# A change to a kernel

A Trainium2 kernel in Tile. Each change is traced through the code before it is run; then its result is given, and at the end why.

## The inputs

From the reference program:

~~~python
D_MODEL = 1024
BATCH = 1
SEQ = 1024
DEPTH = 2
GRID_W = 64
CTX_LEN = 256
N_MIXERS = 4
EPS = 1e-6
ROPE_THETA = 10000.0
Q_BLOCK = 128
FNET_GROUPS = 8
FNET_GROUP_DIM = D_MODEL // FNET_GROUPS
DIFF_HEAD_DIM = 64
DIFF_HEADS = D_MODEL // (2 * DIFF_HEAD_DIM)
HGRN_EXPAND = 128
HGRN_HEADS = D_MODEL // HGRN_EXPAND
HGRN_HEAD_V = D_MODEL // HGRN_HEADS
HGRN_FORGET_DIM = HGRN_HEADS * HGRN_EXPAND
HGRN_CHUNK = 64
GQA_HEAD_DIM = 128
GQA_Q_HEADS = D_MODEL // GQA_HEAD_DIM
GQA_KV_HEADS = 2
GQA_GROUP = GQA_Q_HEADS // GQA_KV_HEADS
D_FF = -(-8 * D_MODEL // (3 * 256)) * 256
N_FNET_LAYERS = len(range(0, DEPTH, N_MIXERS))
N_DIFF_LAYERS = len(range(1, DEPTH, N_MIXERS))
N_HGRN_LAYERS = len(range(2, DEPTH, N_MIXERS))
N_GQA_LAYERS = len(range(3, DEPTH, N_MIXERS))
kernel_name = 'hybrid_interleaved_dit_trunk'
_drawn_inputs = setup_inputs
def setup_inputs(seed: int = 0) -> dict:
    key = jax.random.key(seed)
    ks = iter(jax.random.split(key, 32))
    D = D_MODEL
    def nrm(shape, scale):
        return jax.random.normal(next(ks), shape, jnp.float32) * scale
    def gain(shape):
        return 1.0 + nrm(shape, 0.05)
    return {
        'x': nrm((BATCH, SEQ, D), 1.0),
        'c': nrm((BATCH, D), 1.0),
        'ctx': nrm((BATCH, CTX_LEN, D), 1.0),
        'c_ctx': nrm((D,), 1.0),
        'w_ada': nrm((DEPTH, D, 6 * D), 0.5 * D ** -0.5),
        'b_ada': nrm((DEPTH, 6 * D), 0.02),
        'norm_gain': gain((DEPTH, 2, D)),
        'ffn_w_in': nrm((DEPTH, D, 2 * D_FF), D ** -0.5),
        'ffn_w_out': nrm((DEPTH, D_FF, D), D_FF ** -0.5),
        'fnet_w_out': nrm((N_FNET_LAYERS, D, D), D ** -0.5),
        'fnet_b_out': nrm((N_FNET_LAYERS, D), 0.02),
        'diff_w_in': nrm((N_DIFF_LAYERS, D, 3 * D), D ** -0.5),
        'diff_q_gain': gain((N_DIFF_LAYERS, 2, DIFF_HEAD_DIM)),
        'diff_k_gain': gain((N_DIFF_LAYERS, 2, DIFF_HEAD_DIM)),
        'diff_lambda': nrm((N_DIFF_LAYERS, 4, DIFF_HEAD_DIM), 0.1),
        'diff_subln_gain': gain((N_DIFF_LAYERS, 2 * DIFF_HEAD_DIM)),
        'diff_w_out': nrm((N_DIFF_LAYERS, D, D), D ** -0.5),
        'hgrn_w_in': nrm((N_HGRN_LAYERS, D, 5 * D), D ** -0.5),
        'hgrn_lower_bound': nrm((2, DEPTH, HGRN_FORGET_DIM), 1.0),
        'hgrn_norm_gain': gain((N_HGRN_LAYERS, HGRN_HEAD_V)),
        'hgrn_w_out': nrm((N_HGRN_LAYERS, D, D), D ** -0.5),
        'gqa_w_in': nrm((N_GQA_LAYERS, D, (GQA_Q_HEADS + 2 * GQA_KV_HEADS) * GQA_HEAD_DIM), D ** -0.5),
        'gqa_q_gain': gain((N_GQA_LAYERS, GQA_HEAD_DIM)),
        'gqa_k_gain': gain((N_GQA_LAYERS, GQA_HEAD_DIM)),
        'gqa_w_out': nrm((N_GQA_LAYERS, D, D), D ** -0.5),
    }
def setup_inputs(seed=0):
    import zlib
    import numpy as np
    out = dict(_drawn_inputs(seed))
    spreads = {}
    factors = {'fnet_b_out': 8.0,
     'diff_q_gain': 8.0,
     'diff_k_gain': 8.0,
     'diff_lambda': 4.231,
     'diff_subln_gain': 5.649}
    for name, (base, spread) in spreads.items():
        noise = np.random.default_rng([zlib.crc32(name.encode()), seed]).standard_normal(out[name].shape)
        drawn = base * np.exp(spread * noise) if base else spread * noise
        out[name] = __import__('jax').numpy.asarray(drawn.astype(out[name].dtype))
    for name, factor in factors.items():
        out[name] = (out[name] * factor).astype(out[name].dtype)
    return out
~~~

## The kernel

This version passes the check below. Parts that the changes do not touch are left out, as marked.

~~~python
import math
from contextlib import ExitStack
import numpy as np
import concourse.bass as bass
import concourse.tile as tile
from concourse import mybir
from concourse.masks import make_identity
F32 = mybir.dt.float32
F32R = mybir.dt.float32r
BF16 = mybir.dt.bfloat16
I32 = mybir.dt.int32
AF = mybir.ActivationFunctionType
ALU = mybir.AluOpType
AX = mybir.AxisListType
PSUM = bass.MemoryType.PSUM
DRAM = bass.MemoryType.DRAM
P = 128
D = 1024
NC = D // P
L = 1024
LC = 256
T = L + LC
# ... lines 23 to 28 left out
TGS = [(0, 512, 0), (512, 512, 0), (1024, 256, 1)]
def trunk(tc, a, dbg=None, stop=99):
    nc = tc.nc
    V, S, G, PE = nc.vector, nc.scalar, nc.gpsimd, nc.tensor
    es = ExitStack()
    cst = es.enter_context(tc.tile_pool(name="cst", bufs=1))
    dram = es.enter_context(tc.tile_pool(name="scratch", bufs=1, space=DRAM))
    def r32(ap):
        return ap.bitcast(F32)
    def mm3(out, wh, wl, mh, ml, start, stop):
        PE.matmul(out, wh, mh, start=start, stop=False)
        PE.matmul(out, wh, ml, start=False, stop=False)
        PE.matmul(out, wl, mh, start=False, stop=stop)
    def split(hl, src, lo_eng=None):
        S.activation(out=hl[:, 0], in_=src, func=AF.Copy)
        (lo_eng or V).tensor_tensor(out=hl[:, 1], in0=src, in1=r32(hl[:, 0]), op=ALU.subtract)
    def rsqrt_ops(y, v, t, steps=3):
        yi = y.bitcast(I32)
        V.tensor_scalar(yi, v.bitcast(I32), 1, None, op0=ALU.logical_shift_right)
        yield
        V.tensor_scalar(yi, yi, -1, 0x5F3759DF, op0=ALU.mult, op1=ALU.add)
        yield
        for _ in range(steps):
            V.tensor_tensor(out=t, in0=y, in1=y, op=ALU.mult)
            yield
            V.scalar_tensor_tensor(out=t, in0=t, scalar=-0.5, in1=v, op0=ALU.mult, op1=ALU.mult)
            yield
            V.scalar_tensor_tensor(out=y, in0=t, scalar=1.5, in1=y, op0=ALU.add, op1=ALU.mult)
            yield
    def run(*gens):
        gens = list(gens)
        while gens:
            for g in list(gens):
                try:
                    next(g)
# ... lines 64 to 67 left out
    pend = []
    def later(n, fn):
        pend.append([n, fn])
    def tick(n=1):
        for _ in range(n):
            due = []
            for p in pend:
                p[0] -= 1
                if p[0] <= 0:
                    due.append(p)
            for p in due:
                pend.remove(p)
                p[1]()
    def flush():
        while pend:
            tick()
    ident = cst.tile([P, P], F32, name="ident")
    make_identity(nc, ident)
    identr = cst.tile([P, P], F32R, name="identr")
    V.tensor_copy(identr, ident)
    ones = cst.tile([P, P], F32, name="ones")
    V.memset(ones, 1.0)
    main = ExitStack()
    ps = main.enter_context(tc.tile_pool(name="ps", bufs=8, space=PSUM, reuse_waits="tile"))
    wp = main.enter_context(tc.tile_pool(name="wp", bufs=8))
    sp = main.enter_context(tc.tile_pool(name="sp", bufs=4))
    up = main.enter_context(tc.tile_pool(name="up", bufs=1))
    turn = [0]
    def unit(k, dtype=F32R):
        return up.tile([P, 2, 512], dtype, name=f"un{k}", bufs=1)
    def bank():
# ... lines 99 to 105 stand in the diff
    def u2():
        return up.tile([P, 2, 256], F32R, name="u2", bufs=10)
    def s2():
        return sp.tile([P, 512], F32, name="s2", bufs=4)
    def whl():
        return wp.tile([P, 2, 512], F32R, name="whl", bufs=8)
    def wbig(name):
        return wp.tile([P, 1024], F32, name=name, tag="whl", bufs=8)
    def wload(src, lo_eng=None):
        raw = wp.tile([P, 512], F32, name="raw", bufs=3)
        if len(src.shape) == 3:
            nc.sync.dma_start(raw.rearrange("p (a b) -> p a b", a=src.shape[1]), src)
# ... lines 118 to 120 left out
        split(w, raw, lo_eng)
# ... lines 122 to 125 left out
    fm = ph1.enter_context(tc.tile_pool(name="fm", bufs=1, side="right"))
    mo = fm.tile([P, 2, 4, 512], F32R, name="mo")
    me = fm.tile([P, 2, 2, 512], F32R, name="me")
    mc = fm.tile([P, 2, 2, 256], F32R, name="mc")
    cs = cst.tile([P, 2, P], F32, name="cs")
    PAIRS = (0, 2, 1, 3)
    xs_ = {}
    for n, i in enumerate(PAIRS):
# ... lines 134 to 136 left out
        G.dma_start(mo[:, :, i], a["dfto"][:, i * P:(i + 1) * P, :].rearrange("s p k -> p s k"))
        if n % 2:
            j = n // 2
            G.dma_start(me[:, :, j], a["dfte"][:, j * P:(j + 1) * P, :].rearrange("s p k -> p s k"))
    rows1 = fm.tile([112, P], F32, name="rows1")
    rows2 = fm.tile([41, P], F32, name="rows2")
# ... lines 143 to 149 left out
    cond = cst.tile([P, NC, 2], F32, name="cond")
    bada = [vec[:, 16:64], vec[:, 64:112]]
    gain = [[vec[:, 112 + 16 * l + 8 * m:120 + 16 * l + 8 * m] for m in range(2)] for l in range(2)]
    fnet_b = vec[:, 144:152]
    subln = vec[:, 152:153]
    mods = [cst.tile([P, 2, 48], F32, name=f"mods{l}") for l in range(2)]
    def vectors():
        pv = bank()
        PE.transpose(out=pv[:, 0:112], in_=rows1, identity=ident[:112, :112])
        PE.transpose(out=pv[:, 112:153], in_=rows2, identity=ident[:41, :41])
        V.tensor_copy(vec, pv[:, 0:153])
        S.activation(out=cond[:, :, 0], in_=vec[:, 0:8], func=AF.Silu)
        S.activation(out=cond[:, :, 1], in_=vec[:, 8:16], func=AF.Silu)
    def ada_pe(l, half):
        pp = bank(), bank()
        n = 0
        for ch in range(NC):
            for q in range(2):
                w = wp.tile([P, 512], F32, name="wada", tag="raw" if n % 5 < 3 else "araw", bufs=3 if n % 5 < 3 else 2)
                n += 1
                c0 = half * 1024 + q * 512
                nc.sync.dma_start(w, a["w_ada"][l, ch * P:(ch + 1) * P, c0:c0 + 512])
                PE.matmul(pp[q][0:2, :], cond[:, ch, :], w, start=ch == 0, stop=ch == NC - 1)
                yield
        ms = [s2() for _ in range(2)]
        for q in range(2):
            V.tensor_copy(ms[q][0:2, :], pp[q][0:2, :])
        yield
        pt = bank()
        for k in range(8):
            PE.transpose(out=pt[:, 2 * k:2 * k + 2], in_=ms[k // 4][0:2, (k % 4) * P:(k % 4 + 1) * P], identity=ident[0:2, 0:2])
        V.tensor_tensor(out=mods[l][:, :, half * 8:half * 8 + 8], in0=pt[:, 0:16].rearrange("p (k c) -> p c k", c=2),
                        in1=bada[l][:, half * 8:half * 8 + 8].unsqueeze(1).broadcast_to([P, 2, 8]), op=ALU.add)
    def ada_steps(l, blk, conds, dve, wbuf=None, abuf=None, ahead=1, lag=2):
        accs = {c: abuf(c) if abuf else wp.tile([P, 512], F32, name=f"acc{c}", bufs=1) for c in conds}
        ws = {}
        def araw(name):
            return wp.tile([P, 512], F32, name=name, tag="araw", bufs=2)
        def load(ch):
            if ch < NC:
# ... lines 190 to 203 stand in the diff
            load(ch + ahead)
            yield None
            w = ws[ch]
            for c in conds:
                sc = cond[:, ch, c:c + 1]
                if ch == 0:
                    S.activation(out=accs[c], in_=w, func=AF.Copy, scale=sc)
                elif c in dve:
                    V.scalar_tensor_tensor(out=accs[c], in0=w, scalar=sc, in1=accs[c], op0=ALU.mult, op1=ALU.add)
                else:
                    pr = araw("prod") if wbuf else w if c == conds[-1] else wp.tile([P, 512], F32, name="prod", bufs=1)
                    S.activation(out=pr, in_=w, func=AF.Copy, scale=sc)
                    G.tensor_tensor(out=accs[c], in0=accs[c], in1=pr, op=ALU.add)
        if abuf:
# ... lines 218 to 222 left out
    def ada_chain(l, blks, dve=(), done=None):
        late = []
        def finish():
            blk, fin = late.pop()
            fin()
            if done:
                done(blk)
        for blk, conds, *kw in blks:
            n = 0
            for fin in ada_steps(l, blk, conds, dve, **(kw[0] if kw else {})):
                if fin:
                    late.append((blk, fin))
                    break
                n += 1
                if late and n == 5:
                    finish()
                yield True
            else:
                if done:
                    done(blk)
        while late:
            for _ in range(3):
                yield True
            finish()
    def pump(g, n):
        for _ in range(n):
            if next(g, "end") == "end":
                return
    def mod(l, c, kind):
        return mods[l][:, c, kind * 8:kind * 8 + 8]
    def amul(l, c, which):
        t = cst.tile([P, NC], F32, name=f"amul{l}{c}{which}")
        V.scalar_tensor_tensor(out=t, in0=mod(l, c, 1 + 3 * which), scalar=1.0, in1=gain[l][which],
                               op0=ALU.add, op1=ALU.mult)
        return t
    fds = {dh: [unit(8 * dh + k) for k in range(8)] for dh in range(2)}
    xcs = []
    for i in range(2):
        x = unit(16 + i, F32).rearrange("p s d -> p (s d)")
        nc.sync.dma_start(x, xc[i * P:(i + 1) * P, :])
        xcs.append(x)
# ... lines 264 to 280 left out
    def fold(i, dh):
        xa, xb = (xs_[i, h][:, dh * 512:(dh + 1) * 512] for h in range(2))
        r = rs[f"x{i}"][:, 1]
        S.activation(out=xb, in_=xb, func=AF.Copy, scale=r[:, 1:2])
        V.tensor_scalar(xa, xa, r[:, 0:1], None, op0=ALU.mult)
        yield
        f = s2()
        V.tensor_tensor(out=f, in0=xa, in1=xb, op=ALU.subtract)
        yield
        fo[i, dh] = fds[dh][i]
        S.activation(out=fo[i, dh][:, 0], in_=f, func=AF.Copy)
        G.tensor_tensor(out=xa, in0=xa, in1=xb, op=ALU.add)
        yield
        V.tensor_tensor(out=fo[i, dh][:, 1], in0=f, in1=r32(fo[i, dh][:, 0]), op=ALU.subtract)
        yield
        if i >= 2:
# ... lines 297 to 299 left out
            for m, op in enumerate((ALU.add, ALU.subtract)):
                f = s2()
                G.tensor_tensor(out=f, in0=x0, in1=xa, op=op)
                fs.append(f)
            for m in range(2):
                u = fe[m, j, dh] = fds[dh][4 + 2 * j + m]
                S.activation(out=u[:, 0], in_=fs[m], func=AF.Copy)
                V.tensor_tensor(out=u[:, 1], in0=fs[m], in1=r32(u[:, 0]), op=ALU.subtract)
                yield
    uo, ue = {}, {}
    def odd_mm(pt, i, dc):
        u = fo[i, dc // 4]
        dsl = slice((dc % 4) * P, (dc % 4 + 1) * P)
        mm3(pt, u[:, 0, dsl], u[:, 1, dsl], mo[:, 0, i], mo[:, 1, i], i == PAIRS[0], i == PAIRS[-1])
    def even_mm(dc):
        pt = bank()
        dsl = slice((dc % 4) * P, (dc % 4 + 1) * P)
        for m in range(2):
            msl = slice(m * 256, (m + 1) * 256)
            for j in range(2):
                u = fe[m, j, dc // 4]
                mm3(pt[:, msl], u[:, 0, dsl], u[:, 1, dsl], me[:, 0, j, msl], me[:, 1, j, msl], j == 0, j == 1)
        return pt
    def uslot(dc, e):
        return unit((18, 19, 20, 0, 1, 2, 3, 4)[2 * dc + e]) if dc < 4 else whl()
    def even_evac(dc, pt):
        u = ue[dc] = uslot(dc, 1)
        p3 = pt.rearrange("p (m k) -> p m k", m=2)
        hl = [u[:, s].rearrange("p (k m) -> p m k", m=2) for s in range(2)]
        S.activation(out=hl[0], in_=p3, func=AF.Copy)
        V.tensor_tensor(out=hl[1], in0=p3, in1=r32(hl[0]), op=ALU.subtract)
    def odd_evac(dc, pt):
        uo[dc] = uslot(dc, 0)
        split(uo[dc], pt)
    ada_sc = ada_pe(0, 1)
    half = []
    def own_buf(k):
        if not half:
            for u in (2, 3, 4, 16, 17):
# ... lines 339 to 346 stand in the diff
    run(rstd_ops(f"x{PAIRS[0]}"))
    for n, i in enumerate(PAIRS):
        run(fold(i, 0))
        if n == 0:
            pts = {dc: bank() for dc in range(4)}
        if n == 3:
            vectors()
            pump(ada_sc, 16)
        for dc in range(4):
            odd_mm(pts[dc], i, dc)
        if n < 3:
            nx = PAIRS[n + 1]
            squares([xs_[nx, h] for h in range(2)], f"x{nx}")
            run(rstd_ops(f"x{nx}"), fold(i, 1))
        else:
            run(fold(i, 1))
    for dc in range(4):
# ... lines 364 to 370 stand in the diff
            odd_mm(pt, i, dc)
        odd_evac(dc, pt)
        even_evac(dc, even_mm(dc))
        if dc == 4:
            pump(ada_sc, 1)
        if dc == 5:
            pump(ada_sc, 1)
            A1.extend(amul(0, c, 0) for c in range(2))
        if dc == 6:
            squares(xcs, "c")
            run(rstd_ops("c"))
    fc = {}
    for dq in range(4):
        for i in range(2):
            dsl = slice(dq * 256, (dq + 1) * 256)
            hl = fc[i, dq] = u2()
            r = rs["c"][:, 1, i:i + 1]
            S.activation(out=hl[:, 0], in_=xcs[i][:, dsl], func=AF.Copy, scale=r)
            V.scalar_tensor_tensor(out=hl[:, 1], in0=xcs[i][:, dsl], scalar=r, in1=r32(hl[:, 0]),
# ... lines 390 to 395 stand in the diff
            f = fc[i, dc // 2]
# ... lines 397 to 449 stand in the diff
        for j in range(n // P):
            x = wbig("xr")
            nc.sync.dma_start(x, (xc if c else xl)[(0 if c else t0) + j * P:(0 if c else t0) + (j + 1) * P, :])
            xs.append(x)
        return xs
# ... lines 455 to 465 stand in the diff
            for c in range(2):
                A2[c] = amul(0, c, 1)
            while waiting:
                waiting.pop(0)()
    def shift():
        sh = sp.tile([P, NC, 2], F32, name="sh", bufs=1)
        for c in range(2):
            V.tensor_scalar(sh[:, :, c], mod(0, c, 0), 16.0 if c else 32.0, None, op0=ALU.mult)
        pz = bank()
        for k in range(NC):
            PE.matmul(pz[:, 2 * k:2 * k + 2], cs[:, 0], sh[:, k], start=True, stop=True)
        V.tensor_tensor(out=y0, in0=y0, in1=pz[:, 0:16].rearrange("p (k c) -> p c k", c=2), op=ALU.add)
        hl = sp.tile([P, 2, 2, NC], F32R, name="y0hl", bufs=1)
        V.tensor_copy(hl[:, 0], y0)
        V.tensor_tensor(out=hl[:, 1], in0=y0, in1=r32(hl[:, 0]), op=ALU.subtract)
# ... lines 481 to 496 stand in the diff
    XT = xp.tile([P, NC, T], F32, name="XT")
    def xturn(g, xs):
        t0, n, c = TGS[g]
        for k in range(NC):
            pt = bank()
# ... lines 502 to 508 stand in the diff
        for k in range(NC):
            xk = XT[:, k, t0:t0 + n]
            if k == 0:
                S.activation(out=acc, in_=xk, func=AF.Square)
# ... lines 513 to 519 stand in the diff
                PE.matmul(pt[:, 2 * j:2 * j + 2], acc[:, j * P:(j + 1) * P], ones[:, 0:2], start=True, stop=True)
            sm = sp.tile([P, 3, 8], F32, name="sm", bufs=2)
            v, y, t = sm[:, 0, 0:nt], sm[:, 1, 0:nt], sm[:, 2, 0:nt]
            V.tensor_scalar(v, pt[:, 0:2 * nt:2], 1.0 / D, EPS, op0=ALU.mult, op1=ALU.add)
            rsqrt(y, v, t)
            dg = s2()[:, 0:n].rearrange("p (j q) -> p j q", j=nt)
            V.tensor_tensor(out=dg, in0=ident.unsqueeze(1).broadcast_to([P, nt, P]),
                            in1=y.unsqueeze(2).broadcast_to([P, nt, P]), op=ALU.mult)
            later(d2, lambda: apply(dg))
        def apply(dg):
            rb = bank()[:, 0:n]
            PE.matmul(rb, ones, dg.rearrange("p j q -> p (j q)"), start=True, stop=True)
            for k in range(NC):
                tt = s2()[:, 0:n]
                V.scalar_tensor_tensor(out=tt, in0=XT[:, k, t0:t0 + n], scalar=Am[:, k:k + 1], in1=rb,
                                       op0=ALU.mult, op1=ALU.mult)
                S.activation(out=hs[k][:, 0], in_=tt, func=AF.Identity, bias=sh[:, k:k + 1])
                V.scalar_tensor_tensor(out=hs[k][:, 1], in0=tt, scalar=sh[:, k:k + 1], in1=r32(hs[k][:, 0]),
                                       op0=ALU.add, op1=ALU.subtract)
# ... lines 539 to 581 stand in the diff
        def win(f):
            return [[wload(a["ffn_w_in"][l, h * 512:(h + 1) * 512, c0:c0 + P].rearrange("(k p) n -> p k n", p=P))
                     for h in range(2)] for c0 in (f * P, DFF + f * P)]
        def gate_up(f, wu, gs):
            sil = {}
            for part in range(2):
                for g in gs:
                    n = TGS[g][1]
                    pt = bank()[:, 0:n]
                    for k in range(NC):
                        ksl = slice((k % 4) * P, (k % 4 + 1) * P)
                        w = wu[part][k // 4]
                        mm3(pt, w[:, 0, ksl], w[:, 1, ksl], hs[g][k][:, 0], hs[g][k][:, 1], k == 0, k == NC - 1)
                    if part == 0:
                        sil[g] = s2()[:, 0:n]
                        S.activation(out=sil[g], in_=pt, func=AF.Silu)
                    else:
                        V.tensor_tensor(out=sil[g], in0=pt, in1=sil[g], op=ALU.mult)
                        acts[f, g] = u4a() if n == 512 else u2()
                        split(acts[f, g], sil[g])
                    tick()
        def wout(fs):
            return {(f, h): wload(a["ffn_w_out"][l, f * P:(f + 1) * P, h * 512:(h + 1) * 512]) for h in range(2) for f in fs}
        def down(fs, wo, g):
            t0, n, c = TGS[g]
            for nn in range(NC):
                nsl = slice((nn % 4) * P, (nn % 4 + 1) * P)
                pt = bank()[:, 0:n]
                for f in fs:
                    w = wo[f, nn // 4]
                    mm3(pt, w[:, 0, nsl], w[:, 1, nsl], acts[f, g][:, 0], acts[f, g][:, 1], f == fs[0], f == fs[-1])
                xs = XT[:, nn, t0:t0 + n]
                V.scalar_tensor_tensor(out=xs, in0=pt, scalar=gmod[c][:, nn:nn + 1], in1=xs, op0=ALU.mult, op1=ALU.add)
                if nn % 4 == 3:
                    tick()
        for b, fs in enumerate(blocks[:-2]):
            if b == 0:
                wus = [win(f) for f in fs]
                for g in tgs:
                    for f in fs:
                        gate_up(f, wus[f], (g,))
                    if g != tgs[-1] and pend:
                        flush()
            else:
                for f in fs:
                    gate_up(f, win(f), tgs)
            per_block(b)
            wo = wout(fs)
            for g in tgs:
                down(fs, wo, g)
        fa, fb = NF - 2, NF - 1
        gate_up(fa, win(fa), tgs)
        per_block(NF // 2 - 1)
        wb = win(fb)
        wo = None
        for g in tgs:
            gate_up(fb, wb, (g,))
            if wo is None:
                wo = wout((fa, fb))
            down((fa, fb), wo, g)
            flush()
            after(g)
    xres = dram.tile([P, NC, L], F32, name="xres")
    h1 = {}
    A3 = {}
    def mods1(blk):
        if blk == 3:
            for c in range(2):
                A3[c] = amul(1, c, 0)
    ada1_ = ada_chain(1, [(blk, (0, 1) if blk < 4 else (0,)) for blk in range(12)], done=mods1)
    def pace(g):
        def step():
# ... lines 654 to 659 stand in the diff
                pass
            pace(ada1_)
    def after0(g):
        t0, n, c = TGS[g]
        if c == 0:
            nc.sync.dma_start(xres[:, :, t0:t0 + n], XT[:, :, t0:t0 + n])
        h1[g] = hunits(g)
        norm_mod(g, A3[c], mod(1, c, 0), h1[g], d1=3, d2=1)
    ffn(0, ORD, hs, [mod(0, c, 5) for c in range(2)], ada1, after0)
    if dbg and "XT0b" in dbg:
        nc.sync.dma_start(dbg["XT0b"], XT)
    kD = dram.tile([2 * H, P, T], F32, name="kD")
    qD = dram.tile([2 * H, P, L], F32, name="qD")
    vD = dram.tile([2, T, D], F32, name="vD")
    def qkv_w(cb):
        return [wload(a["diff_w_in"][0, k * P:(k + 1) * P, cb * 512:(cb + 1) * 512]) for k in range(NC)]
    def qkv_mm(t, ws):
        g, tl = (t // 4, t % 4)
        tsl = slice(tl * P, (tl + 1) * P)
        pt = bank()
        for k in range(NC):
            hk = h1[g][k]
            PE.matmul(pt, hk[:, 0, tsl], ws[k][:, 0], start=k == 0, stop=False)
            PE.matmul(pt, hk[:, 0, tsl], ws[k][:, 1], start=False, stop=False)
            PE.matmul(pt, hk[:, 1, tsl], ws[k][:, 0], start=False, stop=k == NC - 1)
        return pt
    def v_tile(t, cb, ws):
        pt = qkv_mm(t, ws)
        vv = u4()
        split(vv, pt)
        nc.sync.dma_start(vD[:, t * P:(t + 1) * P, (cb - 4) * 512:(cb - 3) * 512].rearrange("s p e -> p s e"), r32(vv))
        tick()
    ws = qkv_w(4)
    for t in (4, 5, 6, 7, 0, 1, 2, 3, 8, 9):
        if t in (0, 8):
            flush()
        v_tile(t, 4, ws)
    flush()
# ... lines 698 to 704 left out
    for j, nm in enumerate(("diff_q_gain", "diff_k_gain")):
        nc.sync.dma_start(gns[:, j, :], a[nm].rearrange("o c d -> o (c d)").broadcast_to([P, P]))
    V.tensor_scalar(gns[:, 0, :], gns[:, 0, :], HD ** -0.5, None, op0=ALU.mult)
    for j in range(2):
        for s in range(2):
            for cc in range(2):
                V.tensor_tensor(out=tabs[:, j, s, :, cc * HD:(cc + 1) * HD], in0=rope[:, s],
                                in1=gns[:, j, cc * HD:(cc + 1) * HD].unsqueeze(1).broadcast_to([P, 8, HD]), op=ALU.mult)
    def q2(nm, bufs=2):
        return qp.tile([P, 512], F32, name=nm, bufs=bufs)
    def qk_tiles(ts, cb, typ, ws):
        n = len(ts)
        sm = sp.tile([P, 3, 16], F32, name="smq", bufs=2)
        pts = []
        for i, t in enumerate(ts):
            pt = qkv_mm(t, ws)
            sq = q2("sq")
# ... lines 722 to 747 left out
        def fin(t, hl):
# ... lines 749 to 754 left out
            dst = (qD if typ == 0 else kD)
# ... lines 756 to 775 left out
    pss = ph4.enter_context(tc.tile_pool(name="pss", bufs=2, space=PSUM, reuse_waits="tile"))
# ... lines 777 to 780 left out
    V.tensor_tensor(out=lpp, in0=lp[:, 0:4:2], in1=lp[:, 1:4:2], op=ALU.mult)
    ls = cst.tile([P, 4], F32, name="ls")
    V.tensor_reduce(out=ls[:, 0:2], in_=lpp, axis=AX.X, op=ALU.add)
    S.activation(out=ls[:, 2:4], in_=ls[:, 0:2], func=AF.Exp)
    nlam = cst.tile([P, 1], F32, name="nlam")
    V.tensor_tensor(out=nlam, in0=ls[:, 3:4], in1=ls[:, 2:3], op=ALU.subtract)
# ... lines 787 to 810 left out
    def qk_units(h, qg):
# ... lines 812 to 822 left out
        def unit(j, c):
            jsl = slice(j * P, (j + 1) * P)
            col = lambda i: st[:, i, j:j + 1]
            sc = pss.tile([P, 2, 512], F32, name="sc")
            for bk in range(2):
                scores(sc[:, bk], c, jsl, slice(bk * 512, (bk + 1) * 512))
            if c == 0:
                ct[j] = pst.tile([P, 2, LC], F32, name="ct", bufs=1)
                for cc in range(2):
                    scores(ct[j][:, cc], cc, jsl, slice(L, T))
            e = ap.tile([P, T], F32, name=f"e{c}", bufs=NE[c])
            V.tensor_scalar(e[:, 0:L], sc.rearrange("p a b -> p (a b)"), -1.0, 3.0e38, op0=ALU.mult, op1=ALU.min, accum_out=col(c))
            V.tensor_scalar(e[:, L:T], ct[j][:, c], -1.0, col(c), op0=ALU.mult, op1=ALU.min, accum_out=col(4 + c))
            S.activation(out=e, in_=e, func=AF.Exp, scale=-1.0, bias=col(4 + c), accum_out=col(10 + c))
            es_[c] = e
            if c == 1:
                V.reciprocal(col(12), col(11))
                V.scalar_tensor_tensor(out=col(12), in0=col(12), scalar=nlam, in1=col(10), op0=ALU.mult, op1=ALU.mult)
                if j in POOLM:
                    G.tensor_tensor(out=es_[1], in0=es_[1], in1=col(12).broadcast_to([P, T]), op=ALU.mult)
                else:
                    S.activation(out=es_[1], in_=es_[1], func=AF.Copy, scale=col(12))
                G.tensor_tensor(out=es_[0], in0=es_[0], in1=es_[1], op=ALU.add)
                wts[j] = es_[0]
        return [lambda j=j, c=c: unit(j, c) for j in range(4) for c in range(2)], st, wts
    posts = {}
    def post(h, qg, po, st):
# ... lines 850 to 853 left out
        S.activation(out=of, in_=po, func=AF.Copy)
        def p1():
            pt = pst.tile([P, 512], F32, name="pt")
# ... lines 857 to 876 left out
        def p2(q, on):
            pt = pst.tile([P, 512], F32, name="pt")
# ... lines 879 to 883 left out
            S.activation(out=oT[q, h], in_=pt, func=AF.Copy, scale=sg)
        later(2, p1)
# ... lines 886 to 894 left out
    def advance(target):
        nonlocal done
        while done < target:
# ... lines 898 to 905 left out
    for gi, (h, qg) in enumerate(groups):
# ... lines 907 to 909 left out
        for kt in range(10):
            pt = pst.tile([P, 512], F32, name="pt")
            for j in range(4):
                PE.transpose(out=pt[:, j * P:(j + 1) * P], in_=wts[j][:, kt * P:(kt + 1) * P], identity=ident)
            wt = ap.tile([P, 2, 512], F32R, name="wt", bufs=3)
            split(wt, pt)
            advance(8 * (gi + 1) + LEAD + (8 * (kt + 1) + 9) // 10)
            PE.matmul(po, vs[:, 0, kt], wt[:, 0], start=kt == 0, stop=False)
            PE.matmul(po, vs[:, 1, kt], wt[:, 0], start=False, stop=False)
            PE.matmul(po, vs[:, 0, kt], wt[:, 1], start=False, stop=kt == 9)
            tick()
        post(h, qg, po, st)
    flush()
# ... lines 923 to 929 left out
    wp = ph5.enter_context(tc.tile_pool(name="wp5", bufs=8, reuse_waits="tile"))
    sp = ph5.enter_context(tc.tile_pool(name="sp5", bufs=6, reuse_waits="tile"))
    up5 = ph5.enter_context(tc.tile_pool(name="up5", bufs=8, reuse_waits="tile"))
    def osplit(g):
        os_ = []
        for k in range(NC):
            o = up5.tile([P, 2, 512], F32R, name="u4a", bufs=8)
            split(o, oT[g, k])
            os_.append(o)
        return os_
    xp = ph5.enter_context(tc.tile_pool(name="xp5", bufs=1, side="right", reuse_waits="tile"))
    XT = xp.tile([P, NC, L], F32, name="XT5")
    A4 = amul(1, 0, 1)
    hs = {}
    for g in range(2):
# ... lines 945 to 951 stand in the diff
    if dbg and "XT1a" in dbg:
        nc.sync.dma_start(dbg["XT1a"], XT)
    out = a["out"].rearrange("o t d -> (o t) d")
    def store(g):
        t0, n, c = TGS[g]
        for j in range(n // P):
            tsl = slice(t0 + j * P, t0 + (j + 1) * P)
            o = wp.tile([P, 2, 512], F32, name="o", tag="raw2", bufs=2)
            for q in range(2):
                pt = bank()
                for k in range(4):
                    PE.transpose(out=pt[:, k * P:(k + 1) * P], in_=XT[:, q * 4 + k, tsl], identity=ident)
                (S.copy if q else V.tensor_copy)(out=o[:, q], in_=pt)
            nc.sync.dma_start(out[tsl, :], o.rearrange("p a b -> p (a b)"))
    ffn(1, (0, 1), hs, [mod(1, 0, 5)], lambda b: None, store)
    flush()
# ... lines 968 to 977 left out
def consts():
    l = np.arange(512)[:, None]
    def cols(c, s, n):
        w = 2 * np.pi / n
        return lambda rows: np.concatenate([np.cos(w * ((rows * c) % n)), np.sin(w * ((rows * s) % n))], axis=1)
    me = np.concatenate([cols(4 * np.arange(129), 4 * np.arange(1, 128), 1024)(l[:256]),
                         cols(4 * np.arange(128) + 2, 4 * np.arange(128) + 2, 1024)(l[:256])], axis=1) / 32
# ... lines 985 to 992 left out
    an = np.concatenate([(t // 64).astype(f32)[:, None] * inv, (t % 64).astype(f32)[:, None] * inv], axis=1).astype(f32)
# ... lines 994 to 996 left out
_INS = ["x", "c", "ctx", "c_ctx", "w_ada", "b_ada", "norm_gain", "ffn_w_in", "ffn_w_out", "fnet_w_out", "fnet_b_out",
        "diff_w_in", "diff_q_gain", "diff_k_gain", "diff_lambda", "diff_subln_gain", "diff_w_out"]
# ... lines 999 to 1011 left out
~~~

## The check

Each version is built for the chip and then run in the instruction-level simulator with its race detector on. The run must end, and the outputs must be finite and agree with the reference within bounds. A version can fail by a data race, a semaphore race, a deadlock, NaN or inf, wrong values, a read of memory that it has not written, or a refusal by the build. The simulator fills memory that was never written with NaN and refuses most reads of bytes that still belong to an earlier tile. Tile gives a tile its slot at its first write; tiles of one tag take their slots in the order in which the code first writes them, while other ready work may be reordered; a deadlock over slots is found when the kernel is built.

## Change 1, to the kernel above

~~~diff
--- before.py
+++ after.py
@@ -99,7 +99,7 @@
         return ps.tile([P, 512], F32, name="ps")
     def u4():
         turn[0] += 1
-        return unit((0, 1, 18, 19, 20)[turn[0] % 5])
+        return unit((2, 3, 4, 16, 17)[turn[0] % 5])
     def u4a():
         return u4() if up5 is None else up5.tile([P, 2, 512], F32R, name="u4a", bufs=8)
     up5 = None
@@ -190,14 +190,13 @@
                 ws[ch] = wbuf(ch) if wbuf else araw("aw")
                 nc.sync.dma_start(ws[ch], a["w_ada"][l, ch * P:(ch + 1) * P, blk * 512:(blk + 1) * 512])
         def fin():
-            pt = bank()
-            nn = len(conds)
-            for i, c in enumerate(conds):
+            for c in conds:
+                pt = bank()
                 for j in range(4):
-                    PE.matmul(pt[:, 8 * i + 2 * j:8 * i + 2 * j + 2], accs[c][:, j * P:(j + 1) * P], ones[:, 0:2], start=True, stop=True)
-            V.tensor_tensor(out=mods[l][:, conds[0]:conds[0] + nn, blk * 4:blk * 4 + 4],
-                            in0=pt[:, 0:8 * nn:2].rearrange("p (c j) -> p c j", j=4),
-                            in1=bada[l][:, blk * 4:blk * 4 + 4].unsqueeze(1).broadcast_to([P, nn, 4]), op=ALU.add)
+                    PE.transpose(out=pt[:, j * P:(j + 1) * P], in_=accs[c][:, j * P:(j + 1) * P], identity=ident)
+                dst = mods[l][:, c, blk * 4:blk * 4 + 4]
+                V.tensor_reduce(out=dst, in_=pt.rearrange("p (j d) -> p j d", j=4), axis=AX.X, op=ALU.add)
+                V.tensor_tensor(out=dst, in0=dst, in1=bada[l][:, blk * 4:blk * 4 + 4], op=ALU.add)
         for ch in range(ahead):
             load(ch)
         for ch in range(NC):
@@ -339,8 +338,8 @@
                 t = unit(u, F32)
                 half.extend(t[:, s] for s in range(2))
         return half[k]
-    own = [{"wbuf": lambda ch: own_buf(4 + ch % 6), "abuf": lambda c, n=n: own_buf(2 * n + c), "ahead": 5} for n in range(2)]
-    ada0 = ada_chain(0, [(4, (0, 1)), (5, (0, 1))] + [(blk, (0, 1), own[n % 2]) for n, blk in enumerate((0, 1, 6, 7, 8, 9))]
+    own = [{"wbuf": lambda ch: own_buf(4 + ch % 6), "abuf": lambda c, n=n: own_buf(2 * n + c), "ahead": 3} for n in range(2)]
+    ada0 = ada_chain(0, [(blk, (0, 1), own[n % 2]) for n, blk in enumerate((0, 1, 6, 7, 8, 9))]
                      + [(10, (0, 1)), (11, (0, 1))], dve=(0,), done=lambda blk: ada_done(blk))
     pts = {}
     squares([xs_[PAIRS[0], h] for h in range(2)], f"x{PAIRS[0]}")
@@ -364,7 +363,6 @@
         odd_evac(dc, pts[dc])
         even_evac(dc, even_mm(dc))
     A1 = []
-    gbd = []
     for dc in range(4, 8):
         pt = bank()
         for i in PAIRS:
@@ -390,6 +388,8 @@
                                    op0=ALU.mult, op1=ALU.subtract)
     yts = {}
     y0 = cst.tile([P, 2, NC], F32, name="y0")
+    csu = fm.tile([P, 2, 2, P], F32R, name="csu")
+    split(csu, cs)
     def ctx_dft(dc):
         pt = bank()
         for i in range(2):
@@ -397,53 +397,56 @@
             dsl = slice((dc % 2) * P, (dc % 2 + 1) * P)
             mm3(pt[:, 0:256], f[:, 0, dsl], f[:, 1, dsl], mc[:, 0, i], mc[:, 1, i], i == 0, i == 1)
         uc = sp.tile([P, 2, 256], F32R, name="uc", tag="s2", bufs=4)
-        split(uc, pt[:, 0:256])
+        sc = A1[1][:, dc:dc + 1]
+        S.activation(out=uc[:, 0], in_=pt[:, 0:256], func=AF.Copy, scale=sc)
+        V.scalar_tensor_tensor(out=uc[:, 1], in0=pt[:, 0:256], scalar=sc, in1=r32(uc[:, 0]), op0=ALU.mult, op1=ALU.subtract)
         return uc
     def group_mats(dc):
-        out = []
-        for c in range(2):
-            m = fm.tile([P, 2, 2, P], F32R, name=f"csa{c}", bufs=2)
-            sc = A1[c][:, dc:dc + 1]
-            S.activation(out=m[:, 0], in_=cs, func=AF.Copy, scale=sc)
-            V.scalar_tensor_tensor(out=m[:, 1], in0=cs, scalar=sc, in1=r32(m[:, 0]), op0=ALU.mult, op1=ALU.subtract)
-            out.append(m)
-        return out
+        m = fm.tile([P, 2, 2, P], F32R, name="csa", bufs=2)
+        sc = A1[0][:, dc:dc + 1]
+        S.activation(out=m[:, 0], in_=cs, func=AF.Copy, scale=sc)
+        V.scalar_tensor_tensor(out=m[:, 1], in0=cs, scalar=sc, in1=r32(m[:, 0]), op0=ALU.mult, op1=ALU.subtract)
+        return m
     def group_dft(dc, uc, ms):
-        def group(out, m, u, sl, c=0):
-            mm3(out, ms[c][:, 0, m], ms[c][:, 1, m], u[:, 0, sl], u[:, 1, sl], True, True)
+        def group(out, mat, m, u, sl):
+            mm3(out, mat[:, 0, m], mat[:, 1, m], u[:, 0, sl], u[:, 1, sl], True, True)
         y2 = unit(16 + dc % 2, F32)
         pp, pq = bank(), bank()
-        group(pp[:, 0:258], 0, ue[dc], slice(0, 258))
-        group(pq[:, 0:256], 1, ue[dc], slice(256, 512))
-        q = s2()
-        S.activation(out=q[:, 0:255], in_=pq[:, 1:256], func=AF.Copy)
-        V.tensor_copy(y2[:, :, 0:1].rearrange("p a b -> p (a b)"), pp[:, 0:257:256])
-        V.tensor_tensor(out=y2[:, 0, 2:512:2], in0=pp[:, 1:256], in1=q[:, 0:255], op=ALU.subtract)
-        V.tensor_tensor(out=y2[:, 1, 510:0:-2], in0=pp[:, 1:256], in1=q[:, 0:255], op=ALU.add)
+        group(pp[:, 0:258], ms, 0, ue[dc], slice(0, 258))
+        group(pq[:, 0:256], ms, 1, ue[dc], slice(256, 512))
+        pr = fm.tile([P, 512], F32, name="gp", bufs=2)
+        p, q = pr[:, 0:257], pr[:, 257:512]
+        S.activation(out=q, in_=pq[:, 1:256], func=AF.Copy)
+        S.activation(out=p, in_=pp[:, 0:257], func=AF.Copy)
         pp = bank()
-        group(pp[:, 0:256], 0, uo[dc], slice(0, 256))
-        group(pp[:, 256:512], 1, uo[dc], slice(256, 512))
-        q = s2()
-        S.activation(out=q[:, 0:256], in_=pp[:, 256:512], func=AF.Copy)
-        V.tensor_tensor(out=y2[:, 0, 1:512:2], in0=pp[:, 0:256], in1=q[:, 0:256], op=ALU.subtract)
-        V.tensor_tensor(out=y2[:, 1, 511:0:-2], in0=pp[:, 0:256], in1=q[:, 0:256], op=ALU.add)
+        group(pp[:, 0:256], ms, 0, uo[dc], slice(0, 256))
+        group(pp[:, 256:512], ms, 1, uo[dc], slice(256, 512))
+        o = s2()
+        V.tensor_copy(o, pp)
+        G.tensor_copy(y2[:, :, 0:1].rearrange("p a b -> p (a b)"), p[:, 0:257:256])
+        G.tensor_tensor(out=y2[:, 1, 510:0:-2], in0=p[:, 1:256], in1=q[:, 0:255], op=ALU.add)
+        G.tensor_tensor(out=y2[:, 1, 511:0:-2], in0=o[:, 0:256], in1=o[:, 256:512], op=ALU.add)
+        G.tensor_tensor(out=y2[:, 0, 2:512:2], in0=p[:, 1:256], in1=q[:, 0:255], op=ALU.subtract)
+        G.tensor_tensor(out=y2[:, 0, 1:512:2], in0=o[:, 0:256], in1=o[:, 256:512], op=ALU.subtract)
         G.tensor_copy(y0[:, 0, dc:dc + 1], y2[:, 0, 0:1])
-        for g in (1, 0):
-            yts[g, dc] = unit(8 + dc if g else (5, 6, 7, 18, 19, 20, 0, 1)[dc])
-            split(yts[g, dc], y2[:, g])
         pp = bank()
-        group(pp[:, 0:256], 0, uc, slice(0, 256), 1)
-        group(pp[:, 256:512], 1, uc, slice(0, 256), 1)
+        group(pp[:, 0:256], csu, 0, uc, slice(0, 256))
+        group(pp[:, 256:512], csu, 1, uc, slice(0, 256))
         q = s2()
         S.activation(out=q[:, 1:128], in_=pp[:, 385:512], func=AF.Copy)
-        yc = q[:, 256:512]
+        yc = ycs[:, dc % 2]
         V.tensor_copy(yc[:, 0:129:128], pp[:, 0:129:128])
         V.tensor_tensor(out=yc[:, 1:128], in0=pp[:, 1:128], in1=q[:, 1:128], op=ALU.subtract)
         V.tensor_tensor(out=yc[:, 255:128:-1], in0=pp[:, 1:128], in1=q[:, 1:128], op=ALU.add)
         G.tensor_copy(y0[:, 1, dc:dc + 1], yc[:, 0:1])
-        y = u2()
-        split(y, yc)
-        yts[2, dc] = y
+        def rest():
+            for g in (1, 0):
+                yts[g, dc] = unit(8 + dc if g else (5, 6, 7, 18, 19, 20, 0, 1)[dc])
+                split(yts[g, dc], y2[:, g])
+            y = u2()
+            split(y, yc)
+            yts[2, dc] = y
+        return rest
     def xload(g):
         t0, n, c = TGS[g]
         xs = []
@@ -455,11 +458,11 @@
     gb = cst.tile([P, 2, NC], F32, name="gb")
     A2 = {}
     waiting = []
+    ada_g = ada_pe(0, 2)
+    def g1_done():
+        for c in range(2):
+            V.tensor_tensor(out=gb[:, c], in0=mod(0, c, 2), in1=fnet_b, op=ALU.mult)
     def ada_done(blk):
-        if blk == 5:
-            for c in range(2):
-                V.tensor_tensor(out=gb[:, c], in0=mod(0, c, 2), in1=fnet_b, op=ALU.mult)
-            gbd.append(1)
         if blk == 1:
             shift()
         if blk == 9:
@@ -481,16 +484,23 @@
         for c in range(2):
             for k in range(NC):
                 G.tensor_copy(yts[2 * c, k][:, :, 0:1], hl[:, :, c, k:k + 1])
-    prev = None
+    ycs = sp.tile([P, 2, 256], F32, name="ycs", tag="nacc", bufs=1)
+    prev = rest = None
     xr = {}
     for dc in range(NC + 1):
         cur = (ctx_dft(dc), group_mats(dc)) if dc < NC else None
         if dc:
-            group_dft(dc - 1, *prev)
-            pump(ada0, 3 if dc <= 4 else 2)
+            nxt = group_dft(dc - 1, *prev)
+            if rest:
+                rest()
+            rest = nxt
+            pump(ada_g, 3 if dc < 7 else 1)
+            if dc == 8:
+                g1_done()
         if dc == 6:
             xr[1] = xload(1)
         prev = cur
+    rest()
     ph1.close()
     ph2 = ExitStack()
     xp = ph2.enter_context(tc.tile_pool(name="xp", bufs=1, side="right", reuse_waits="tile"))
@@ -502,7 +512,7 @@
             for j, x in enumerate(xs):
                 PE.transpose(out=pt[:, j * P:(j + 1) * P], in_=x[:, k * P:(k + 1) * P], identity=ident)
             S.activation(out=XT[:, k, t0:t0 + n], in_=pt[:, 0:n], func=AF.Identity, bias=gb[:, c, k:k + 1])
-    def norm_mod(g, Am, sh, hs, d1=3, d2=1):
+    def norm_mod(g, Am, sh, hs, d1=3, d2=1, pool=False):
         t0, n, c = TGS[g]
         nt = n // P
         acc = sp.tile([P, 512], F32, name="nacc", bufs=1)[:, 0:n]
@@ -513,7 +523,7 @@
             else:
                 sq = s2()[:, 0:n]
                 S.activation(out=sq, in_=xk, func=AF.Square)
-                V.tensor_tensor(out=acc, in0=acc, in1=sq, op=ALU.add)
+                (G if pool else V).tensor_tensor(out=acc, in0=acc, in1=sq, op=ALU.add)
         def rstd():
             pt = bank()
             for j in range(nt):
@@ -539,43 +549,48 @@
         later(d1, rstd)
     def out_units(w, n):
         return [wload(w[h * 512:(h + 1) * 512, n * P:(n + 1) * P].rearrange("(k p) n -> p k n", p=P)) for h in range(2)]
-    def proj_resid(g, w, ins, gmod, each=None):
-        t0, n, c = TGS[g]
+    def proj_resid(gs, w, ins, gmod, each=None):
         for nn in range(NC):
             wu = out_units(w, nn)
-            pt = bank()[:, 0:n]
-            for k in range(NC):
-                ksl = slice((k % 4) * P, (k % 4 + 1) * P)
-                mm3(pt, wu[k // 4][:, 0, ksl], wu[k // 4][:, 1, ksl], ins[k][:, 0], ins[k][:, 1], k == 0, k == NC - 1)
-            xs = XT[:, nn, t0:t0 + n]
-            V.scalar_tensor_tensor(out=xs, in0=pt, scalar=gmod[c][:, nn:nn + 1], in1=xs, op0=ALU.mult, op1=ALU.add)
+            for g in gs:
+                t0, n, c = TGS[g]
+                pt = bank()[:, 0:n]
+                for k in range(NC):
+                    ksl = slice((k % 4) * P, (k % 4 + 1) * P)
+                    mm3(pt, wu[k // 4][:, 0, ksl], wu[k // 4][:, 1, ksl], ins(g, k)[:, 0], ins(g, k)[:, 1], k == 0, k == NC - 1)
+                xs = XT[:, nn, t0:t0 + n]
+                V.scalar_tensor_tensor(out=xs, in0=pt, scalar=gmod[c][:, nn:nn + 1], in1=xs, op0=ALU.mult, op1=ALU.add)
             if each:
                 each(nn)
             tick()
     def hunits(g):
-        return [u2() if g == 2 else unit(8 + k if g else (2, 3, 4, 5, 6, 7, 16, 17)[k]) for k in range(NC)]
+        return [u2() if g == 2 else unit(8 + k if g else (5, 6, 7, 18, 19, 20, 0, 1)[k]) for k in range(NC)]
     g1 = [mod(0, c, 2) for c in range(2)]
-    while not gbd:
-        next(ada0)
     hs = {}
     ORD = (1, 0, 2)
     def fnet_norm(g):
         hs[g] = hunits(g)
-        norm_mod(g, A2[TGS[g][2]], mod(0, TGS[g][2], 3), hs[g])
-    xturn(1, xr[1])
-    for n, g in enumerate(ORD):
-        nx = ORD[n + 1] if n < 2 else None
-        def each(nn):
-            pump(ada0, 4)
-            if nx is not None and nn == 1:
-                xr[nx] = xload(nx)
-            if nx is not None and nn == 5:
-                xturn(nx, xr[nx])
-        proj_resid(g, a["fnet_w_out"][0], [yts[g, k] for k in range(NC)], g1, each)
+        norm_mod(g, A2[TGS[g][2]], mod(0, TGS[g][2], 3), hs[g], *((3, 1) if g else (3, 1)), pool=True)
+    def when_ready(g):
         if A2:
             fnet_norm(g)
         else:
-            waiting.append(lambda g=g: fnet_norm(g))
+            waiting.append(lambda: fnet_norm(g))
+    def each1(nn):
+        pump(ada0, 4)
+        if nn == 1:
+            xr[0] = xload(0)
+        if nn == 5:
+            xturn(0, xr[0])
+            xr[2] = xload(2)
+        if nn == 7:
+            xturn(2, xr[2])
+    xturn(1, xr[1])
+    proj_resid((1,), a["fnet_w_out"][0], lambda g, k: yts[g, k], g1, each1)
+    when_ready(1)
+    proj_resid((0, 2), a["fnet_w_out"][0], lambda g, k: yts[g, k], g1, lambda nn: pump(ada0, 3 if nn < 6 else 1))
+    for g in (0, 2):
+        when_ready(g)
     def ffn(l, tgs, hs, gmod, per_block, after):
         blocks = [tuple(range(2 * b, 2 * b + 2)) for b in range(NF // 2 - 1)] + [(NF - 2,), (NF - 1,)]
         acts = {}
@@ -654,6 +669,7 @@
             if next(g, "end") != "end":
                 later(1, step)
         step()
+    pace(ada0)
     def ada1(b):
         if b == 0:
             for _ in ada0:
@@ -945,7 +961,8 @@
         t0, n, c = TGS[g]
         nc.sync.dma_start(XT[:, :, t0:t0 + n], xres[:, :, t0:t0 + n])
     for g in range(2):
-        proj_resid(g, a["diff_w_out"][0], osplit(g), [mod(1, 0, 2)])
+        os_ = osplit(g)
+        proj_resid((g,), a["diff_w_out"][0], lambda g, k: os_[k], [mod(1, 0, 2)])
         hs[g] = [(op.tile([P, 2, 512], F32R, name="h5", tag="oT") if g else up5.tile([P, 2, 512], F32R, name="h5"))
                  for _ in range(NC)]
         norm_mod(g, A4, mod(1, 0, 3), hs[g])
~~~

### Trace

1. The diff in order.
 - `u4` now rotates over un2, un3, un4, un16, un17.
 - `fin` in `ada_steps`: transposes plus `tensor_reduce` per condition, one bank each, instead of the ones-matmul.
 - `own`: `ahead` 5 to 3. `ada0` loses blocks 4 and 5. `gbd` goes.
 - New `csu` in `fm`; `uc` is scaled by A1[1]; `group_mats` gives one matrix.
 - `group_dft`: new `gp` tag, `tensor_tensor` work moved to `G`, `ycs` under tag nacc, the splits put off into `rest`.
 - `ada_g = ada_pe(0, 2)` and `g1_done` fill `gb`.
 - `norm_mod` gets `pool`; `proj_resid` takes several groups.
 - `hunits(0)` uses 5,6,7,18,19,20,0,1. The projection loops are rewritten; `pace(ada0)` is added; phase 5 calls `proj_resid((g,), ...)`.

2. `fin`. Four transposes fill 512 columns of one bank; `pt.rearrange("p (j d) -> p j d", j=4)` is [128,4,128] and reduces over d to [128,4], the width of `mods[l][:, c, blk*4:blk*4+4]`. After the transposes each partition holds one output column and d runs over the 128 input rows, so the sum is the one the ones-matmul gave. VectorE may read PSUM, one such input. This closes.

3. `ada_g`. `half=2` covers w_ada columns 2048 to 3071 and mods columns 16..23, which is kind 2, what old blocks 4 and 5 wrote. The generator yields 16 + 1 = 17 times and ends on call 18. The pumps are `3 if dc < 7 else 1`: 18 by dc=6, so `g1_done` at dc=8 reads written mods and `gb` is ready for `xturn`. Closed.

4. `group_dft`. Every new `G` operand is p, q, o or y2; `p, q = pr[:, 0:257], pr[:, 257:512]` is 257 + 255 = 512 SBUF columns, and o is an `s2`. The Trainium skill's PSUM page bars GpSimd from PSUM; none of these operands is there. y2 indices: col 0 from p[0], p[256]; evens 2..510 and odds 1..511 by subtraction; group 1 downwards 510..2 and 511..1. All 512 columns of both halves are filled.

5. Does `rest` outlive its y2? The y2 of dc sits in unit 16 + dc%2. Iteration order is group_dft(dc), then rest(dc-1); y2 of dc+1 wants the slot of dc-1 and is written after rest(dc-1). The last `rest()` precedes `ph1.close()`. `ycs[:, dc % 2]` follows the same spacing. yts[0,3] takes un18 (uo[0]), and uo[0] was read in group_dft(0). Closed. The `fm` change is csa 8 to 4 KiB, plus csu 2 and gp 4: 2 KiB net growth.

6. `own` halves: `ahead=3` over six buffers ch%6 is looser than 5. The five units 2,3,4,16,17 are first touched at the first `next(ada0)`, in `each1(0)`, after all y2 reads. Their last reader is the `fin` of block 9. The new `u4` set overlaps them, so the position of that `fin` matters and must be counted.

7. Count of `ada0`. `ada_steps` does one `yield None` per ch, 8 per block. Lines 218 to 222 after `if abuf:` are left out; the `late` list exists for a yielded `fin`, and alternating accumulators in `own` only make sense if the abuf blocks yield it. Then `ada_chain` runs `finish()` of a block when `late and n == 5` in the next one. Blocks 0,1,6,7,8,9 take calls 1..48; block 10 starts with call 49; `finish()` of block 9, hence `ada_done(9)`, falls in call 53.

8. Calls before the FFN. `each1` pumps 4 for nn 0..7: 32. The second projection pumps `3 if nn < 6 else 1`: 6·3 + 2 = 20. Total 52. Block 1 finishes in call 8·2 + 5 = 21, in `each1(5)`, so `shift` writes yts[0,k] and yts[2,k] before the second projection reads them; that part holds. Block 9 does not finish in 52 calls.

9. So at `when_ready(1)` (call 32) A2 is empty, and `waiting.append(lambda: fnet_norm(g))` is taken; the same for 0 and 2 after call 52. g is a parameter, so each closure keeps its own value. No norm has been emitted yet.

10. Call 53 is the immediate `step()` in `pace(ada0)`. It runs `ada_done(9)`, makes A2 and pops `waiting`: `hs[g] = hunits(g)` and `norm_mod` for 1, 0, 2. `hs` thus has its keys before `ffn(0, ORD, hs, ...)`, with no KeyError. Also the halves' last reader precedes any `u4()`, which closes step 6.

11. Is hs[1] written before `gate_up` reads it? `norm_mod` emits the squares and then `later(d1, rstd)` with d1=3; `rstd` does `later(d2, apply)`, and only `apply` writes `hs[k][:, 0]` and `hs[k][:, 1]`. Between `pace(ada0)` and `ffn` there are only definitions and `ada_chain` construction, with no `tick` or `flush`.

12. Inside `ffn`, at b == 0: `wus = [win(f) for f in fs]` loads weights, then `gate_up(f, wus[f], (g,))` with g=1 issues `mm3(pt, ..., hs[g][k][:, 0], hs[g][k][:, 1], ...)` at once. Its `tick()` comes after the first part's matmuls, and `flush()` only after both f of group 1. The pend counters still stand at 3 when the first matmul is traced. Under the old schedule 53 calls after blocks 4 and 5 fell inside the second projection, whose ticks ran `rstd` and `apply` for group 1; here that projection has ended.

13. What do those matmuls read? `hs[1][k]` is a fresh `unit(8 + k)` tile, held before by yts[1,k]. A tile gets its slot at its first write, and that write comes later in the code. The read therefore has no earlier writer in its own tile; the dependency tracker can only order the later write behind it. At best the slot still holds yts[1,k], another tile's bytes.

14. Could the hidden lines rescue it? A directly called `fin()` for abuf blocks would finish block 9 by call 49, but group 1's norm must then be ticked three plus one times within the rest of the projection. Calls 47..50 span nn=5 (calls 48..50) into nn=6, leaving ticks after nn=5,6,7, that is three: rstd runs but `apply` does not. Either reading leaves hs[1] unwritten.

15. Phase 5: `os_ = osplit(g)` is used by the lambda in the same trip, so late binding does no harm.

16. Weighing. Steps 2 to 6 and 15 close. Step 12 is fixed by trace order, on every schedule: the first FFN matmuls for group 1 read hs[1] tiles before any write to them. The forecast is a refusal of a read of unwritten or foreign memory; a build-time complaint or a slot deadlock over the same tiles is the lesser possibility.

Verdict before the run: it reads memory that it has not written, or goes out of bounds (chance of passing: 8 in 100).

### Result

The version read memory that it had not written, or went out of bounds.

~~~text
RuntimeError: Attempt to read data for sbuf tensor un8_2555 (id: 348) accessed memory that's potentially conflicting with
  - un8_807 (line 97, 
~~~

## Trying a fix

Step 12 found this. The message, cut after its first conflict, names un8_2555, which is hs[1][0] from unit(8 + k); un8_807 (line 97) is an earlier tile of that unit. A repair must run rstd and apply before ffn; after pace(ada0), the norms are already queued.

~~~diff
--- before.py
+++ after.py
@@ -671,4 +671,5 @@
         step()
     pace(ada0)
+    tick(4)
     def ada1(b):
         if b == 0:
~~~

With d1=3 and d2=1, the third tick runs all pending rstd and the fourth every apply, so hs[1], hs[0] and hs[2] are written before the first gate_up. Three dg tiles then share four s2 slots with tt, and three sm tiles share two; each can be released by PE or V work, and the build already accepted three queued norms sharing nacc. A slot deadlock, or a fault hidden behind the first, remains possible but less likely than a pass. Chance of passing: 80 in 100.

The patched version passed the check.

The pass confirms that `tick(4)` cures the fault: every `apply` is in the code before `gate_up` reads `hs`. The patched version was not run on a chip. "A repair must run rstd and apply before ffn" is too strict: inside `ffn`, before the first `gate_up`, would do. The patch gives up deferring groups 0 and 2 behind group 1's first matmuls, and `ffn` still has no guard of its own before the first `gate_up`.

## Why change 1 failed

The rule comes from the stated check: most reads of bytes that still belong to an earlier tile are refused, and a tile gets its slot at its first write. A read written before that first write therefore has nothing in its own tile to wait for.

Before the change, A2 likely came inside the second projection (the lag rests on left-out lines), whose ticks ran `apply`. A chip would be harmed too: the matmul would take whatever the slot last held (not run).

The trace in hindsight. The forecast was right, by the real cause: steps 8 to 12 decide it. Their counts of 52 and 32 + 20 hold against the code, and 53 and 21 hold if the left-out lines yield `fin`. Step 11 misplaces one thing: the `ada_chain` construction stands before `pace(ada0)`, and only definitions follow it, so its conclusion holds. Step 12's "The pend counters still stand at 3" holds for the three `rstd` entries only: `pace` has also queued `step` with a count of 1, which writes none of `hs`.

Step 14 is false in "Calls 47..50 span nn=5 (calls 48..50) into nn=6": call 47 lies in nn=4, calls 48 to 50 fill nn=5, and nn=6 holds call 51. Its conclusion stands, with three ticks left.

Step 7, step 14 and the old-schedule remark in step 12 rest on left-out lines after `if abuf:`. Step 13's earlier holder `yts[1,k]` follows from `unit(8 + dc if g else ...)`, but the printed part of the message does not confirm it. The first result settles the slot-deadlock doubt of step 16: the build ended and the read was refused. The pass of the patched version bears out that the missing ticks were the fault, and shows no second one behind it.

To carry over. When a change moves pump counts or drops generator blocks, count the calls to the one whose callback queues a deferred write, then the ticks left before the first line that reads that tile.
